# A change to a kernel

A Trainium2 kernel in Tile for eight cores. Each change is traced through the code before it is run; then its result is given, and at the end why.

## The reference

~~~python
import math
import jax, jax.numpy as jnp
from jax import lax
import numpy as np
D_MODEL = 1024
BATCH = 1
SEQ = 1024
DEPTH = 2
DEC_BATCH = 1
DEC_SEQ = 256
PAST_LEN = 128
GRID_W = 64
HEAD_DIM = 64
N_Q_HEADS = 8
N_KV_HEADS = 2
Q_PER_KV = N_Q_HEADS // N_KV_HEADS
Q_WIDTH = N_Q_HEADS * HEAD_DIM
KV_WIDTH = N_KV_HEADS * HEAD_DIM
SG_GROUPS = 8
SG_GROUP_DIM = 64
SG_WIDTH = SG_GROUPS * SG_GROUP_DIM
CHUNK = 128
Q_BLOCK = 128
D_FF = 2048
CONV_W = 3
ROPE_THETA = 10000.0
EPS = 1e-6
IN_WIDTH = Q_WIDTH + 2 * KV_WIDTH + 2 * SG_WIDTH + 2 * D_MODEL
kernel_name = "hybrid_gqa_gmlp_convffn_encoder"
def rmsnorm(x, g):
    xf = x.astype(jnp.float32)
    y = xf * lax.rsqrt(jnp.mean(xf * xf, axis=-1, keepdims=True) + EPS)
    return (y * g.astype(jnp.float32)).astype(x.dtype)
def axial_rope_tables(seq_len, dtype):
    t = jnp.arange(seq_len)
    row = (t // GRID_W).astype(jnp.float32)
    col = (t % GRID_W).astype(jnp.float32)
    half = HEAD_DIM // 2
    freq = ROPE_THETA ** (-jnp.arange(0, half, 2, dtype=jnp.float32) / half)
    ang_r = row[:, None] * freq[None, :]
    ang_c = col[:, None] * freq[None, :]
    return (jnp.cos(ang_r).astype(dtype), jnp.sin(ang_r).astype(dtype),
            jnp.cos(ang_c).astype(dtype), jnp.sin(ang_c).astype(dtype))
def _rot_half(x, cos, sin):
    x1, x2 = jnp.split(x, 2, axis=-1)
    c = cos[:, None, :]
    s = sin[:, None, :]
    return jnp.concatenate([x1 * c - x2 * s, x1 * s + x2 * c], axis=-1)
def apply_axial_rope(x, tabs):
    cr, sr, cc, sc = tabs
    xr, xc = jnp.split(x, 2, axis=-1)
    return jnp.concatenate([_rot_half(xr, cr, sr), _rot_half(xc, cc, sc)], axis=-1)
def gqa_attention(q, k, v):
    b, s, _, d = q.shape
    nb = s // Q_BLOCK
    scale = 1.0 / math.sqrt(HEAD_DIM)
    qb = q.reshape(b, nb, Q_BLOCK, N_KV_HEADS, Q_PER_KV, d).transpose(1, 0, 2, 3, 4, 5)
    def block(qblk):
        sc = jnp.einsum('bqgrd,bkgd->bgrqk', qblk, k).astype(jnp.float32) * scale
        p = jax.nn.softmax(sc, axis=-1).astype(v.dtype)
        return jnp.einsum('bgrqk,bkgd->bqgrd', p, v)
    o = lax.map(block, qb)
    return o.transpose(1, 0, 2, 3, 4, 5).reshape(b, s, Q_WIDTH)
def spatial_gating(u, vs, sg_norm_g, sg_w, sg_b):
    b, s, _ = u.shape
    n = s // CHUNK
    vs = rmsnorm(vs, sg_norm_g).reshape(b, n, CHUNK, SG_GROUPS, SG_GROUP_DIM)
    sp = jnp.einsum('gpq,bnqgc->bnpgc', sg_w, vs) + jnp.swapaxes(sg_b, 0, 1)[:, :, None]
    return (u.reshape(b, n, CHUNK, SG_GROUPS, SG_GROUP_DIM) * sp).reshape(b, s, SG_WIDTH)
def token_mixer(h, tabs, w_in, q_norm_g, k_norm_g, sg_norm_g, sg_w, sg_b,
                w_branch_a, w_branch_b, w_mix_out):
    b, s, _ = h.shape
    z = h @ w_in
    q, k, v, u, vs, ga, gb = jnp.split(z, np.cumsum(
        [Q_WIDTH, KV_WIDTH, KV_WIDTH, SG_WIDTH, SG_WIDTH, D_MODEL]).tolist(), axis=-1)
    q = rmsnorm(q.reshape(b, s, N_Q_HEADS, HEAD_DIM), q_norm_g)
    k = rmsnorm(k.reshape(b, s, N_KV_HEADS, HEAD_DIM), k_norm_g)
    v = v.reshape(b, s, N_KV_HEADS, HEAD_DIM)
    q = apply_axial_rope(q, tabs)
    k = apply_axial_rope(k, tabs)
    ya = gqa_attention(q, k, v) @ w_branch_a
    yb = spatial_gating(jax.nn.gelu(u), jax.nn.gelu(vs), sg_norm_g, sg_w, sg_b) @ w_branch_b
    m = jax.nn.sigmoid(ga) * ya + jax.nn.sigmoid(gb) * yb
    return m @ w_mix_out
def conv_ffn(h, w_up, conv_w, conv_b, w_down):
    a = h @ w_up
    s = a.shape[1]
    ap = jnp.pad(a, ((0, 0), (CONV_W // 2, CONV_W // 2), (0, 0)))
    c = ap[:, 0:s] * conv_w[0] + ap[:, 1:s + 1] * conv_w[1] + ap[:, 2:s + 2] * conv_w[2] + conv_b
    g, val = jnp.split(c, 2, axis=-1)
    return (jax.nn.gelu(g) * val) @ w_down
def trunk(x, attn_norm_g, w_in, q_norm_g, k_norm_g, sg_norm_g, sg_w, sg_b,
          w_branch_a, w_branch_b, w_mix_out, ffn_norm_g, w_up, conv_w, conv_b,
          w_down, final_norm_g):
    tabs = axial_rope_tables(x.shape[1], x.dtype)
    for l in range(DEPTH):
        x = x + token_mixer(rmsnorm(x, attn_norm_g[l]), tabs, w_in[l], q_norm_g[l],
                            k_norm_g[l], sg_norm_g[l], sg_w[l], sg_b[l],
                            w_branch_a[l], w_branch_b[l], w_mix_out[l])
        x = x + conv_ffn(rmsnorm(x, ffn_norm_g[l]), w_up[l], conv_w[l], conv_b[l], w_down[l])
    return rmsnorm(x, final_norm_g)
def setup_float32(seed: int = 0) -> dict:
    key = jax.random.key(0)
    ks = jax.random.split(key, 20)
    f32 = jnp.float32
    def nrm(k, shape, fan_in):
        return jax.random.normal(k, shape, f32) * (fan_in ** -0.5)
    def gain(k, shape):
        return 1.0 + 0.02 * jax.random.normal(k, shape, f32)
    return {
        "x_prompt": jax.random.normal(ks[0], (BATCH, SEQ, D_MODEL), f32),
        "x_sample": jax.random.normal(ks[1], (DEC_BATCH, DEC_SEQ, D_MODEL), f32),
        "attn_norm_g": gain(ks[2], (DEPTH, D_MODEL)),
        "w_in": nrm(ks[3], (DEPTH, D_MODEL, IN_WIDTH), D_MODEL),
        "q_norm_g": gain(ks[4], (DEPTH, HEAD_DIM)),
        "k_norm_g": gain(ks[5], (DEPTH, HEAD_DIM)),
        "sg_norm_g": gain(ks[6], (DEPTH, SG_WIDTH)),
        "sg_w": nrm(ks[7], (DEPTH, SG_GROUPS, CHUNK, CHUNK), CHUNK),
        "sg_b": gain(ks[8], (DEPTH, SG_GROUPS, CHUNK)),
        "w_branch_a": nrm(ks[9], (DEPTH, Q_WIDTH, D_MODEL), Q_WIDTH),
        "w_branch_b": nrm(ks[10], (DEPTH, SG_WIDTH, D_MODEL), SG_WIDTH),
        "w_mix_out": nrm(ks[11], (DEPTH, D_MODEL, D_MODEL), D_MODEL),
        "ffn_norm_g": gain(ks[12], (DEPTH, D_MODEL)),
        "w_up": nrm(ks[13], (DEPTH, D_MODEL, 2 * D_FF), D_MODEL),
        "conv_w": nrm(ks[14], (DEPTH, CONV_W, 2 * D_FF), CONV_W),
        "conv_b": 0.02 * jax.random.normal(ks[15], (DEPTH, 2 * D_FF), f32),
        "w_down": nrm(ks[16], (DEPTH, D_FF, D_MODEL), D_FF),
        "final_norm_g": gain(ks[17], (D_MODEL,)),
    }
def reference_float32(x_prompt, x_sample, attn_norm_g, w_in, q_norm_g, k_norm_g, sg_norm_g,
              sg_w, sg_b, w_branch_a, w_branch_b, w_mix_out, ffn_norm_g, w_up, conv_w,
              conv_b, w_down, final_norm_g):
    y_prompt = trunk(x_prompt, attn_norm_g, w_in, q_norm_g, k_norm_g, sg_norm_g, sg_w, sg_b,
                     w_branch_a, w_branch_b, w_mix_out, ffn_norm_g, w_up, conv_w, conv_b,
                     w_down, final_norm_g)
    y_sample = trunk(x_sample, attn_norm_g, w_in, q_norm_g, k_norm_g, sg_norm_g, sg_w, sg_b,
                     w_branch_a, w_branch_b, w_mix_out, ffn_norm_g, w_up, conv_w, conv_b,
                     w_down, final_norm_g)
    return (y_prompt, y_sample)
_drawn_inputs = setup_float32
def setup_float32(seed=0):
    import zlib
    import numpy as np
    out = dict(_drawn_inputs(seed))
    spreads = {}
    factors = {'attn_norm_g': 2.934,
     'q_norm_g': 8.0,
     'k_norm_g': 8.0,
     'sg_norm_g': 5.447,
     'sg_b': 5.84,
     'ffn_norm_g': 2.788,
     'conv_b': 2.707,
     'final_norm_g': 2.871}
    for name, (base, spread) in spreads.items():
        noise = np.random.default_rng([zlib.crc32(name.encode()), seed]).standard_normal(out[name].shape)
        drawn = base * np.exp(spread * noise) if base else spread * noise
        out[name] = __import__('jax').numpy.asarray(drawn.astype(out[name].dtype))
    for name, factor in factors.items():
        out[name] = (out[name] * factor).astype(out[name].dtype)
    return out
def setup_inputs():
    return {k: jnp.asarray(v).astype(jnp.bfloat16) for k, v in setup_float32(0).items()}
def reference(**inputs):
    out = reference_float32(**{k: v.astype(jnp.float32) for k, v in inputs.items()})
    return jax.tree.map(lambda v: v.astype(jnp.bfloat16), out)
~~~

## The kernel

This version passes the check below. Parts that the changes do not touch are left out, as marked.

~~~python
from contextlib import nullcontext
import ml_dtypes
import numpy as np
import concourse.bass as bass
from concourse import mybir
from concourse.kernels.custom_comms.mesh import tile_mesh_allgather_device
BF = mybir.dt.bfloat16
F16 = mybir.dt.float16
F32 = mybir.dt.float32
I32 = mybir.dt.int32
ACT = mybir.ActivationFunctionType
ALU = mybir.AluOpType
AX = mybir.AxisListType
GROUPS = [list(range(8))]
CORES = ("core_a", "core_b", "hbm")
C = 160
EPS = 1e-6
JA = 10
S0 = 34
NL = 6
def input_shard_spec():
    return {
        "x_prompt": (None, CORES, None),
        "x_sample": (None, CORES, None),
    }
# ... lines 26 to 41 left out
def part(a, h):
    st = a.ap[-1][0]
    head = [list(d) for d in a.ap[:-1]]
    if h == 0:
        return bass.AP(a.tensor, a.offset + S0 * st, head + [[st, C - 2 * S0]])
    return bass.AP(a.tensor, a.offset, head + [[(C - S0) * st, 2], [st, S0]])
def swap_index(m):
    return m - m % 32 + (m % 32 + 16) % 32
def kernel(tc, ins, outs):
# ... lines 51 to 60 left out
    tok4_np = np.tile(np.eye(32, dtype=np.float32), (4, 4)) / 512
# ... lines 62 to 64 left out
    with (
# ... lines 66 to 72 left out
        tc.tile_pool(name="dp", bufs=1, space=bass.MemoryType.DRAM) as dp,
    ):
# ... lines 75 to 78 left out
        def after(i, *prev):
            for p in prev:
                tc.add_manual_dep(i.ins, (p.ins if hasattr(p.ins, "name") else p).name, order_dep, reason="order")
            return i
        def traced(engine, word=""):
            for i in reversed(nc.cur_bb.bb.instructions):
                if i.engine == engine and word in type(i).__name__ + str(i.name):
                    return i
        def wload(dst, src):
            i = nc.sync.dma_start(dst, src).ins
            if len(wq) >= 3:
                tc.add_manual_dep(i, wq[-3].name, sync_dep, reason="weight queue depth")
            wq.append(i)
        def W(src):
            t = wp.tile([128, src.shape[1], src.shape[2]], BF, tag="w", name="w")
            k = src.shape[1]
            n = 2 if k * src.shape[2] > 2048 else 1
            for a in range(n):
                sl = slice(a * k // n, (a + 1) * k // n)
                wload(t[:, sl], src[:, sl])
            return t
        def pa_(name, shape=None, dt=F32):
            return pA.tile(shape or [128, 512], dt, tag="a", name=name)
        def ps_(name, shape=None):
            return pS.tile(shape or [128, 512], F32, tag="s", name=name)
        def pt_(name, shape, dt=F32):
            return pT.tile(shape, dt, tag="t", name=name)
        xp = ap.tile([128, 1024], BF, tag="y", name="xp")
        xs = ap.tile([32, 1024], BF, tag="ys", name="xs")
        nc.sync.dma_start(xp[:], ins["x_prompt"][0])
        nc.sync.dma_start(xs[:], ins["x_sample"][0])
        cst = cp.tile([128, 640], BF, name="cst")
        nc.scalar.dma_start(cst[:], consts_d[:])
        pra = cp.tile([16, 128], BF, name="pra")
        nc.scalar.dma_start(pra[:], ins["attn_norm_g"].rearrange("l (t p) -> (l t) p", p=128))
        onesd = cp.tile([128, 128], BF, name="onesd")
        nc.gpsimd.memset(onesd[:], 1.0 / 1024)
        epst = cp.tile([128, 1], F32, name="epst")
        nc.gpsimd.memset(epst[:], EPS)
        pr = ap.tile([128, 3, 128], BF, tag="vsn", name="pr", bufs=2)
# ... lines 119 to 125 left out
        rope = ap.tile([128, 2, C], F32, tag="uT", name="rope", bufs=2)
# ... lines 127 to 133 left out
        sgw = ap.tile([128, 2, 8, 128], BF, tag="fT", name="sgw")
        sgg = cp.tile([128, 2, 512], BF, name="sgg")
        sgb = cp.tile([2, 2, 4, 128], BF, name="sgb")
        sgg4 = cp.tile([128, 2, 128], BF, name="sgg4")
        tok4 = cp.tile([128, 128], F32, name="tok4")
        def sg_loads():
            for l in range(2):
                nc.sync.dma_start(
                    sgg4[:, l],
                    ins["sg_norm_g"][l].rearrange("(c f) -> c f", c=4).unsqueeze(1).to_broadcast([4, 32, 128]),
                )
                nc.sync.dma_start(sgg[:, l], ins["sg_norm_g"][l : l + 1, :].to_broadcast([128, 512]))
                nc.sync.dma_start(sgw[:, l], ins["sg_w"][l].rearrange("g (a b) q -> (g a) b q", a=16))
                nc.sync.dma_start(sgb[:, l], ins["sg_b"][l].rearrange("(i h) p -> h i p", h=2))
# ... lines 148 to 151 left out
        permh = cp.tile([128, 128], F16, name="permh")
        nones = cp.tile([128, 128], BF, name="nones")
        nc.gpsimd.memset(nones[:], -1.0)
        mpads = []
        for i in range(2):
            mp = cp.tile([128, 128], BF, name=f"mpad{i}")
# ... lines 158 to 160 left out
        x = [cp.tile([128, 8, w], F32, name=f"x{w}") for w in (C - 2 * S0, 2 * S0)]
        oT = cp.tile([128, 4, C], BF, name="oT")
        ybT = cp.tile([128, 4, C], BF, name="ybT")
        recv = {}
        for l in range(2):
            for pc, nj in ((0, JA), (1, 16 - JA)):
                rv = cp.tile([128, 10, 8 * nj], F16, name=f"recv{l}{pc}")
# ... lines 168 to 172 left out
        ga = cp.tile([128, 16], F32, name="ga")
        par = cp.tile([128, 3, 128], F32, name="par")
        parb = cp.tile([128, 4], BF, name="parb")
        gsw = cp.tile([128, 4], F32, name="gsw")
        parf = par[:].rearrange("p a b -> p (a b)")
        ropes = {}
        def g_attn(l, t):
            return ga[:, l * 8 + t : l * 8 + t + 1]
        def g_ffn(l, t):
            return parf[:, 16 + l * 8 + t : 17 + l * 8 + t]
        def g_fin(t):
            return parf[:, 32 + t : 33 + t]
        def c_b(l, t):
            return parf[:, 64 + l * 32 + t : 65 + l * 32 + t]
        def c_w(l, w, t):
            i = 128 + l * 96 + w * 32 + t
            return parf[:, i : i + 1]
        def par_setup_a():
            ptp = pt_("ptp", [128, 128], BF)
            nc.tensor.transpose(ptp[:], pr[:, 0, :], identb)
            nc.vector.tensor_copy(par[:, 0, :], ptp[:])
            nc.vector.tensor_copy(parb[:], par[:, 0, 0:4])
        def par_setup_b():
            pg = pt_("pg", [128, 4])
            mm(pg[:], permb, parb[:], start=True, stop=True)
            nc.vector.tensor_copy(gsw[:], pg[:])
            rope_tab(0, "k", 2)
        def rope_tab(l, nm, o):
            if True:
                if True:
                    tb = cp.tile([128, 2, C], F32, name=f"rope_{nm}{l}")
                    eng = nc.vector if l == 0 and nm == "k" else nc.gpsimd
                    eng.tensor_scalar(tb[:, 0, :], rope[:, 0, :], par[:, 0, o + l : o + l + 1], None, ALU.mult)
                    eng.tensor_scalar(tb[:, 1, :], rope[:, 1, :], gsw[:, o + l : o + l + 1], None, ALU.mult)
                    ropes[nm, l] = tb
        def par_setup_c():
            ptp = pt_("ptpc", [128, 2, 128], BF)
            for i in range(2):
                nc.tensor.transpose(ptp[:, i, :], pr[:, 1 + i, :], identb)
            nc.vector.tensor_copy(par[:, 1:3, :], ptp[:])
        sgT = cp.tile([128, 2, 8, 128], BF, name="sgT")
        sgTs = cp.tile([128, 2, 8, 32], BF, name="sgTs")
        sgbs = cp.tile([2, 2, 4, 32], BF, name="sgbs")
        def sg_setup(l):
            ptg = pt_("ptg", [128, 8, 128], BF)
            for b in range(8):
                nc.tensor.transpose(ptg[:, b, :], sgw[:, l, b, :], identb)
            nc.vector.tensor_copy(
                sgT[:, l].rearrange("q g (a b) -> q b g a", b=8),
                ptg[:].rearrange("q b (g a) -> q b g a", g=8),
            )
            nc.vector.tensor_copy(sgTs[:, l], sgT[:, l, :, bass.ds(soff, 32)])
            nc.vector.tensor_copy(sgbs[:, l], sgb[:, l, :, bass.ds(soff, 32)])
        def rstd_from(ps, out):
            nc.scalar.activation(out, ps, ACT.Ln, bias=epst[:])
            nc.scalar.activation(out, out, ACT.Exp, scale=-0.5)
        WID = (C - 2 * S0, 2 * S0)
        def half_shape(h, n=None):
            lead = [128] if n is None else [128, n]
            return lead + [WID[h]]
        def like(a, h):
            return a if h == 0 else a.rearrange("p (a b) -> p a b", a=2)
        class Norm:
            def __init__(self):
                self.sq = [tp.tile(half_shape(h, 8), BF, tag=f"sq{h}", name="sq", bufs=1) for h in range(2)]
                self.ps, self.cnt = [None, None], [0, 0]
            def square(self, t0, t1, h):
                nc.scalar.activation(self.sq[h][:, t0:t1, :], x[h][:, t0:t1, :], ACT.Square)
            def add(self, t0, t1, h):
                if self.ps[h] is None:
                    self.ps[h] = pt_("psn", half_shape(h))
                for t in range(t0, t1):
                    mm(self.ps[h][:], onesd[:], self.sq[h][:, t, :], start=self.cnt[h] == 0, stop=self.cnt[h] == 7)
                    self.cnt[h] += 1
            def rstd(self, h):
                rs = tp.tile(half_shape(h), F32, tag=f"rs{h}", name="rs", bufs=1)
                rstd_from(self.ps[h][:], rs[:])
                return rs
        def scale(dst, gain, rs, h):
            for t in range(8):
                d = dst(t)
                sh = (lambda a: a) if len(d.shape) == 2 else (lambda a: like(a, h))
                nc.vector.scalar_tensor_tensor(d, sh(x[h][:, t, :]), gain(t), sh(rs[:]), ALU.mult, ALU.mult)
        def newton(ss, out, scale):
            m = tp.tile([128, 4], F32, tag="nw", name="nw")
            a, b = m[:, 0:1], m[:, 1:2]
            eng = nc.gpsimd
            eng.tensor_scalar(a, ss, scale, EPS, ALU.mult, ALU.add)
            eng.tensor_scalar(out.bitcast(I32), a.bitcast(I32), -0.5, float(0x5F3759DF), ALU.mult, ALU.add)
            for _ in range(2):
                eng.tensor_tensor(b, out, out, ALU.mult)
                eng.tensor_tensor(b, b, a, ALU.mult)
                eng.tensor_scalar(b, b, -0.5, 1.5, ALU.mult, ALU.add)
                eng.tensor_tensor(out, out, b, ALU.mult)
        def layer(l, begin):
            w_in = ins["w_in"][l].rearrange("(t p) c -> p t c", p=128)
            w_kv = W(w_in[:, :, 512:768])
            w_u = W(w_in[:, :, 768:1280])
# ... lines 271 to 275 left out
            w_g += [W(w_in[:, :, 1792 + 512 * i : 2304 + 512 * i]) for i in (3, 0, 1)]
            w_b = W(ins["w_branch_b"][l].rearrange("(t p) c -> p t c", p=128))
            w_a = wp.tile([128, 4, 1024], BF, tag="w", name="w")
            for e in range(2):
                wload(
                    w_a[e * 64 : e * 64 + 64],
                    ins["w_branch_a"][l, e * 256 : e * 256 + 256, :].rearrange("(i d) c -> d i c", i=4),
                )
            mixd = ins["w_mix_out"][l].rearrange("(t p) c -> p t c", p=128)
            w_m = [W(mixd[:, 4 * i : 4 * i + 4, :]) for i in range(2)]
            upd = ins["w_up"][l].rearrange("(t p) c -> p t c", p=128)
            dnd = ins["w_down"][l].rearrange("(t p) c -> p t c", p=128)
            w_ug, w_uv = [], []
            for i in range(4):
# ... lines 290 to 292 left out
            h = ap.tile([128, 8, C], F16, tag="h", name="h")
            def colT(w, ct, k=8, src=None, name="ps", out=None):
                if out is None:
                    out = pa_(name)[:, 0:C]
                src = h if src is None else src
                for t in range(k):
                    mm(out, w[:, t, ct : ct + 128], src[:, t, :], start=t == 0, stop=t == k - 1)
                return out
            send = ap.tile([128, C + 130], F16, tag="send", name="send", bufs=2)
            sends = ap.tile([128, 258], BF, tag="sends", name="sends", bufs=2)
            kv = ap.tile([128, 8, C + 130], F16, tag="kv", name="kv", bufs=2)
            sendv = send[:, C : C + 130].rearrange("p (g d) -> p g d", g=2)
            nc.gpsimd.memset(sends[:, 128:258], 0.0)
            sendsv = sends[0:32, 128:258].rearrange("p (g d) -> p g d", g=2)
            nc.gpsimd.memset(sendv[:, :, 64:65], 1.0)
            nc.gpsimd.memset(sendsv[:, :, 64:65], 1.0)
            psk = pa_("psk")
            u3 = ps_("u3", [128, 3, C])
            u4 = pa_("u4", [128, C])
            def first(hf, mid=None):
                for t in range(8):
                    if mid is not None and t == 4:
                        mid()
                    mm(part(psk[:, 0:C], hf), w_kv[:, t, 0:128], part(h[:, t, :], hf), start=t == 0, stop=t == 7, skip_group_check=True)
                    for i in range(3):
                        mm(part(u3[:, i, :], hf), w_u[:, t, i * 128 : i * 128 + 128], part(h[:, t, :], hf), start=t == 0 and i == 0 and hf == 0, stop=t == 7, skip_group_check=True)
                    mm(part(u4[:], hf), w_u[:, t, 384:512], part(h[:, t, :], hf), start=t == 0, stop=t == 7, skip_group_check=True)
            begin(lambda t, hf: part(h[:, t, :], hf), lambda t: g_attn(l, t), first)
            psv = pa_("psv")
            for t in range(8):
                mm(psv[:, 0:128], h[:, t, 0:128], w_kv[:, t, 128:256], start=t == 0, stop=t == 7)
            sqk = tp.tile([128, C], BF, tag="sqk", name="sqk", bufs=1)
            kraw = tp.tile([128, C], F16, tag="kraw", name="kraw", bufs=1)
# ... lines 326 to 328 left out
            def q_mms(b):
                q2 = ps_("q2", [128, 2, C])
                for ii in range(2):
                    i = 2 * b + ii
                    for t in range(8):
                        for e in range(2):
                            mm(
# ... lines 336 to 339 left out
                                stop=t == 7,
                                skip_group_check=True,
                            )
                return q2
            if l == 0:
                nc.vector.tensor_copy(tok4[:], cst[:, 512:640])
# ... lines 346 to 349 left out
            psm = pt_("psm", [128, C])
            mm(psm[:], blk, sqk[:], start=True, stop=True)
            psw = pt_("psw", [128, C])
            mm(psw[:], permh[:], kraw[:], start=True, stop=True)
            rk = tp.tile([128, C], F32, tag="rk", name="rk", bufs=1)
            rstd_from(psm[:], rk[:])
            t1 = tp.tile([128, C], F32, tag="t1k", name="t1", bufs=1)
            t2 = tp.tile([128, C], F32, tag="t2k", name="t2", bufs=1)
            nc.gpsimd.tensor_tensor(t1[:], kraw[:], ropes["k", l][:, 0, :], ALU.mult)
            nc.vector.tensor_tensor(t2[:], psw[:], ropes["k", l][:, 1, :], ALU.mult)
            nc.vector.tensor_tensor(t2[:], t1[:], t2[:], ALU.add)
            nc.vector.tensor_tensor(send[:, 0:C], t2[:], rk[:], ALU.mult)
            tile_mesh_allgather_device(tc, kv[:], send[:], "R p f -> S p R f", replica_groups=GROUPS)
            q2s.append(q_mms(1))
# ... lines 364 to 368 left out
            qT = ap.tile([128, 4, C], F16, tag="qT", name="qT", bufs=2)
            def q_norm(b):
                q2v = q2s[b][:].rearrange("p a b -> p (a b)")
                sqq = tp.tile([128, 2 * C], BF, tag="sqq", name="sqq")
                nc.scalar.activation(sqq[:], q2v, ACT.Square)
                pm2 = pa_("pm2", [128, 2 * C])
                mm(pm2[:], blk, sqq[:], start=True, stop=True)
                rq = tp.tile([128, 2 * C], F32, tag="rq", name="rq")
                rstd_from(pm2[:], rq[:])
                qn = tp.tile([128, 2, C], F16, tag="qn", name="qn")
                nc.vector.tensor_tensor(qn[:].rearrange("p a b -> p (a b)"), q2v, rq[:], ALU.mult)
                return qn
            def q_rope(b, qn):
                pw2 = pa_("pw2", [128, 2, C])
                mm(pw2[:], permh[:], qn[:], start=True, stop=True)
                t1 = tp.tile([128, 2, C], F32, tag="t1", name="t1q", bufs=1)
                t2 = tp.tile([128, 2, C], F32, tag="t2", name="t2q", bufs=1)
                cb = ropes["q", l][:, 0:1, :].to_broadcast([128, 2, C])
                sb2 = ropes["q", l][:, 1:2, :].to_broadcast([128, 2, C])
                nc.gpsimd.tensor_tensor(t1[:], qn[:], cb, ALU.mult)
                nc.vector.tensor_tensor(t2[:], pw2[:], sb2, ALU.mult)
                nc.vector.tensor_tensor(qT[:, 2 * b : 2 * b + 2, :], t1[:], t2[:], ALU.add)
            qn0 = q_norm(0)
            psv2 = pt_("psv2", [32, 128])
# ... lines 393 to 396 left out
            uT = ap.tile([128, 4, C], BF, tag="uT", name="uT", bufs=2)
            def vs_mms(c0, n):
                ps = pa_("psvn")
                for t in range(8):
                    mm(ps[0:n, :], h[:, t, c0 : c0 + n], w_vs[:, t, :], start=t == 0, stop=t == 7)
                return ps
            def vs_norm(ps, dst):
                vg = tp.tile([128, 512], F32, tag="vg", name="vg", bufs=1)
                tc.keep_in_program_order(nc.scalar.activation(vg[:], ps[:], ACT.Gelu_apprx_tanh))
                jk = tp.tile([128, 512], BF, tag="jk", name="jk", bufs=1)
                ss = tp.tile([128, 2], F32, tag="ss", name="ss")
                tc.keep_in_program_order(nc.scalar.activation(jk[:], vg[:], ACT.Square, accum_out=ss[:, 0:1]))
                nc.gpsimd.tensor_tensor(vg[:], vg[:], sgg[:, l], ALU.mult)
                newton(ss[:, 0:1], ss[:, 1:2], 1.0 / 512)
                nc.gpsimd.tensor_scalar(dst, vg[:], ss[:, 1:2], None, ALU.mult)
            def vs_sample():
                ps = pa_("psvs", [128, 128])
                for t in range(8):
                    for c in range(4):
                        mm(ps[c * 32 : c * 32 + 32, :], h[:, t, 128:160], w_vs[:, t, c * 128 : c * 128 + 128], start=t == 0, stop=t == 7, tile_position=(0, c * 32), skip_group_check=True)
                vg = tp.tile([128, 128], F32, tag="vg4", name="vg4", bufs=1)
                tc.keep_in_program_order(nc.scalar.activation(vg[:], ps[:], ACT.Gelu_apprx_tanh))
                jk = tp.tile([128, 512], BF, tag="jk", name="jk", bufs=1)
                ss = tp.tile([128, 3], F32, tag="ss4", name="ss4")
                tc.keep_in_program_order(nc.scalar.activation(jk[:, 0:128], vg[:], ACT.Square, accum_out=ss[:, 0:1]))
                nc.gpsimd.tensor_tensor(vg[:], vg[:], sgg4[:, l], ALU.mult)
                return vg, ss
            def vs_sample2(vg, ss):
                pss = pt_("pss", [128, 1])
                mm(pss[:], tok4[:], ss[:, 0:1], start=True, stop=True)
                nc.vector.tensor_copy(ss[:, 2:3], pss[:])
                newton(ss[:, 2:3], ss[:, 1:2], 1.0)
                nc.gpsimd.tensor_scalar(sends[:, 0:128], vg[:], ss[:, 1:2], None, ALU.mult)
            vsn = ap.tile([128, 512], BF, tag="vsn", name="vsn", bufs=2)
            vs4 = vs_sample()
            q_rope(0, qn0)
            tc.keep_in_program_order(nc.scalar.activation(uT[:, 0:3, :], u3[:], ACT.Gelu_apprx_tanh))
            tc.keep_in_program_order(nc.scalar.activation(uT[:, 3, :], u4[:], ACT.Gelu_apprx_tanh))
            vss = ap.tile([128, 512], BF, tag="vss", name="vss", bufs=2)
            v_s = ap.tile([128, 2, 130], BF, tag="v_s", name="v_s", bufs=2)
            tg = ap.tile([128, 16, C], BF, tag="tg", name="tg")
            def gates(j0, n):
                pg = pa_("psg", [128, 3, C])
                for j in range(n):
                    colT(w_g[(j0 + j) // 4], ((j0 + j) % 4) * 128, out=pg[:, j, :])
                nc.scalar.activation(tg[:, j0 : j0 + n, :], pg[:, 0:n, :], ACT.Tanh, scale=0.5)
            def spatial(vsrc, wsg, bias, c0, n):
                ps = pa_("pssp", [128, 4, n])
                mm(ps[:], sel, bias, start=True, stop=False, skip_group_check=True)
                for i in range(4):
                    for hf in range(2):
                        g = 2 * i + hf
                        mm(ps[hf * 64 : hf * 64 + 64, i, :], vsrc[:, g * 64 : g * 64 + 64], wsg[:, g, :], start=False, stop=True, skip_group_check=True)
                nc.vector.tensor_tensor(ybT[:, :, c0 : c0 + n], ps[:], uT[:, :, c0 : c0 + n], ALU.mult)
            half = [slice(0, 64), slice(64, 128)]
            class Unit:
                def __init__(self, n, i):
                    self.n, self.i = n, i
                    self.q = qs if i is None else qT[:, i, 0:128]
                    self.nk = 2 if i is None else 8
                    self.nb = 1 if i is None else 2
                    self.mxp = tp.tile([128, 2, 2], F32, tag="mxp", name="mxp")
                def scores(self, bs):
                    for b in bs:
                        for e in range(2):
                            S = ps_("S")
                            if self.i is None:
                                mm(S[:, 0:256], qs[half[e], :], ks[half[e], :], start=True, stop=True)
                                nc.vector.tensor_reduce(self.mxp[:, e, 0:1], S[:, 0:256], AX.X, ALU.max)
                            else:
                                mm(S[:], self.q[half[e], :], kv[half[e], 4 * b : 4 * b + 4, 0:128], start=True, stop=True)
                                nc.vector.tensor_reduce(self.mxp[:, e, b : b + 1], S[:], AX.X, ALU.max)
                def rowmax(self):
                    mp = mpads[self.n % 2]
                    nc.vector.tensor_reduce(mp[:, 0:128:64], self.mxp[:, :, 0 : self.nb], AX.X, ALU.max)
                    pm = pt_("pmt", [128, 128], BF)
                    nc.tensor.transpose(pm[:], mp[:], identb)
                    self.mrow = tp.tile([128, 128], BF, tag="mrow", name="mrow")
                    nc.scalar.copy(self.mrow[:], pm[:])
                    self.PT = tp.tile([128, 2, 8, 128], BF, tag="PT", name="PT")
                def probs(self, b):
                    nk = min(4, self.nk)
                    STs = [pa_("ST", [128, nk, 128]) for _ in range(2)]
                    for e in range(2):
                        mm(STs[e][:], nones[half[e], :], self.mrow[half[e], :].unsqueeze(1).to_broadcast([64, nk, 128]), start=True, stop=False, skip_group_check=True)
                    for k in range(nk):
                        for e in range(2):
                            kk = ks[half[e], k * 128 : k * 128 + 128] if self.i is None else kv[half[e], 4 * b + k, 0:128]
                            mm(STs[e][:, k, :], kk, self.q[half[e], :], start=False, stop=True, skip_group_check=True)
                    for e in range(2):
                        nc.scalar.activation(self.PT[:, e, 4 * b : 4 * b + nk, :], STs[e][:], ACT.Exp, scale=0.125)
                def values(self):
                    self.av = pt_("av", [128, 2, 65])
                    for b in range(self.nb):
                        for e in range(2):
                            for kt in range(4 * b, min(4 * b + 4, self.nk)):
                                v = v_s[:, kt, e * 65 : e * 65 + 65] if self.i is None else kv[:, kt, C + e * 65 : C + e * 65 + 65]
                                mm(self.av[:, e, :], self.PT[:, e, kt, :], v, start=kt == 0 and e == 0, stop=kt == self.nk - 1, skip_group_check=True)
                    rc = tp.tile([128, 2], F32, tag="rc", name="rc")
                    nc.vector.reciprocal(rc[:], self.av[:, :, 64])
                    self.on = tp.tile([128, 2, 64], BF, tag="on", name="on")
                    nc.vector.tensor_tensor(self.on[:], self.av[:, :, 0:64], rc[:].unsqueeze(2).to_broadcast([128, 2, 64]), ALU.mult)
                def out(self):
                    po = pt_("po", [128, 128], BF)
                    nc.tensor.transpose(po[:], self.on[:].rearrange("p a b -> p (a b)"), identb)
                    if self.i is None:
                        nc.scalar.copy(oT[:, :, 128:160], po[:].rearrange("p (a b) -> p a b", a=4))
                    else:
                        nc.scalar.copy(oT[:, self.i, 0:128], po[:])
            mT = ap.tile([128, 8, C], BF, tag="mT", name="mT")
            mb = ap.tile([128, 8, C], F32, tag="fT", name="mb")
            def branch_b(t):
                pb = colT(w_b, t * 128, k=4, src=ybT, name="pb")
                nc.vector.scalar_tensor_tensor(mb[:, t, :], tg[:, t, :], 1.0, pb, ALU.add, ALU.mult)
            order = [0, 1, 2, 3, None]
            units = []
            pvs = vs_mms(0, 128)
            vs_norm(pvs, vsn[:])
            tc.keep_in_program_order(nc.scalar.preload_act_table_set("exp_and_others"))
            q_rope(1, qn1)
            vs_sample2(*vs4)
            gath = dp.tile([256, 4, 258], BF, name=f"gath{l}")
            tile_mesh_allgather_device(tc, gath[:], sends[:], "R (c t) f -> S (R t) c f", sizes={"c": 4}, replica_groups=GROUPS)
            nc.gpsimd.dma_start(v_s[:], gath[:, 0, 128:258].rearrange("(k p) f -> p k f", k=2))
            nc.gpsimd.dma_start(vss[:].rearrange("p (c f) -> p c f", c=4), gath[bass.ds((pid_g // 4) * 128, 128), :, 0:128])
            ks = ap.tile([128, 256], F16, tag="ks", name="ks")
            nc.gpsimd.tensor_copy(ks[:].rearrange("p (r c) -> p r c", r=8), kv[:, :, 128:160])
            qs = ap.tile([128, 128], F16, tag="qs", name="qs")
            nc.gpsimd.tensor_copy(qs[:].rearrange("p (i c) -> p i c", i=4), qT[:, :, 128:160])
            for n in range(7):
# ... lines 527 to 532 left out
                if 1 <= n < 6:
                    units[n - 1].rowmax()
                if n == 1 and l == 0:
                    sg_setup(0)
                if n >= 2:
# ... lines 538 to 549 left out
                if 1 <= n < 6:
                    units[n - 1].probs(0)
                if 1 <= n < 5 and order[n] is not None:
                    units[n].scores([1])
                if n >= 2:
                    units[n - 2].out()
                if 1 <= n < 6 and order[n - 1] is not None:
                    units[n - 1].probs(1)
                if n == 2:
                    spatial(vsn, sgT[:, l], sgb[:, l], 0, 128)
                    if l == 0:
                        sg_setup(1)
# ... lines 562 to 569 left out
            for t in range(8):
                pa = colT(w_a, t * 128, k=4, src=oT, name="pa")
                ma = tp.tile([128, C], F32, tag="ma", name="ma")
# ... lines 573 to 576 left out
            def sums(name, h, o0, o1, pool):
                return (pool.tile(half_shape(h, o1 - o0), F32, tag="a" if pool is pA else "s", name=name), o0, o1, h)
            def acc(g, wt, src, k, first, last):
                t, o0, o1, h = g
                for o in range(o0, o1):
                    mm(like(t[:, o - o0, :], h), wt[:, o * 128 : o * 128 + 128], part(src[:, k, :], h), start=first and o == o0, stop=last, skip_group_check=True)
            def mixk(g, ks_):
                t, o0, o1, h = g
                for k in ks_:
                    acc(g, w_m[k // 4][:, k % 4, :], mT, k, k == 0, k == 7)
            def mix_out(g, urgent=False):
                with tc.high_priority() if urgent else nullcontext():
                    mix_out_(g)
            def mix_out_(g):
                t, o0, o1, h = g
                xv = x[h][:, o0:o1, :]
                nc.vector.scalar_tensor_tensor(xv, t[:], 0.5, xv, ALU.mult, ALU.add)
                norm.square(o0, o1, h)
# ... lines 595 to 601 left out
            h2 = ap.tile([128, 8, C], F16, tag="h", name="h2")
# ... lines 603 to 615 left out
            fT = ap.tile([128, 16, C], BF, tag="fT", name="fT")
            EA = ap.tile([128, 3, 4, 2, JA], F16, tag="EA", name="EA", bufs=2)
            EB = ap.tile([128, 3, 4, 2, 16 - JA], F16, tag="EB", name="EB", bufs=2)
            cc = {}
            banks = {}
            def up_tile(k):
                j = k // 2
                key = (j, k % 2 if j == 15 else 0)
                if key not in banks:
                    pool = "TSSSAAAT"[j % 8]
                    shape = [128, 512]
                    banks[key] = pt_("psu", shape) if pool == "T" else ps_("psu") if pool == "S" else pa_("psu")
                return banks[key][:, (k % 2) * C : (k % 2) * C + C]
            def up_mm(ps, k, t):
                j, w = k // 2, (w_ug, w_uv)[k % 2]
                mm(ps, w[j // 4][:, t, (j % 4) * 128 : (j % 4) * 128 + 128], h2[:, t, :], start=t == 0, stop=t == 7, skip_group_check=True)
            acts = {}
            def up_out(j):
# ... lines 634 to 636 left out
                def begin_(hf):
                    c1 = tp.tile([128, C], F32, tag=f"c1{hf}", name="c1")
                    nc.scalar.activation(c1[:], pss[hf], ACT.Identity, bias=c_b(l, hf * 16 + j), scale=c_w(l, 1, hf * 16 + j))
                    c1s.append(c1)
                def edges(hf, n):
                    p = pss[hf]
                    for w0, e0, col, gap in ((1, 0, 0, 128), (0, 1, 126, 32)):
                        i = nc.scalar.copy(
                            E[:, w0 : w0 + 2, e0:4:2, hf : hf + n, jj].rearrange("p w e h -> p h e w"),
                            bass.AP(p.tensor, p.offset + col, [list(p.ap[0]), [C, n], [gap, 2], [1, 2]]),
                        )
                    acts["edges", j] = i
                def taps(hf):
                    ps, c1, ft = pss[hf], c1s[hf], hf * 16 + j
                    nc.vector.scalar_tensor_tensor(c1[:, 1:C], ps[:, 0 : C - 1], c_w(l, 0, ft), c1[:, 1:C], ALU.mult, ALU.add)
                    c3 = tp.tile([128, C], BF, tag=f"c3{hf}", name="c3")
                    nc.vector.scalar_tensor_tensor(c3[:, 0 : C - 1], ps[:, 1:C], c_w(l, 2, ft), c1[:, 0 : C - 1], ALU.mult, ALU.add)
                    c3s.append(c3)
# ... lines 655 to 666 left out
                gl = tp.tile([128, C], BF, tag="gl", name="gl")
                acts["gelu", j] = nc.scalar.activation(gl[:, 0:n], c3s[0][:, 0:n], ACT.Gelu_apprx_tanh)
                acts["mul", j] = (nc.gpsimd if j < 14 else nc.vector).tensor_tensor(fT[:, j, 0:n], gl[:, 0:n], c3s[1][:, 0:n], ALU.mult)
            def exchange(pc, E):
                tile_mesh_allgather_device(tc, recv[l, pc][:, 1:9, :], E[:, 1].rearrange("p e h j -> p (e h j)"), "R p f -> S p R f", replica_groups=GROUPS)
            def patch(pc, E, nj, j0):
                eng, pid = (nc.gpsimd, pid_g) if pc == 0 else (nc.vector, pid_v)
                rv = recv[l, pc][:].rearrange("p r (e f) -> p r e f", e=4)
                for wsl, e0, off, se in ((0, 0, pid, 1), (2, 1, pid + 2, 0)):
                    acts["copy", pc] = eng.tensor_copy(
                        E[:, wsl, e0:4:2].rearrange("p e h j -> p e (h j)"),
                        rv[:, bass.ds(off, 1), se:4:2, :].rearrange("p o e f -> p (o e) f"),
                    )
                ce = tp.tile([128, 3, 4, 2, nj], F32, tag=f"ce{pc}", name="ce", bufs=1)
                for w in (1, 0, 2):
                    i = 128 + l * 96 + w * 32
                    wv = parf[:, i : i + 32].rearrange("p (h j) -> p h j", h=2)[:, :, j0 : j0 + nj]
                    eng.tensor_tensor(ce[:, w], E[:, w], wv.unsqueeze(1).to_broadcast([128, 4, 2, nj]), ALU.mult)
                i = 64 + l * 32
                bv = parf[:, i : i + 32].rearrange("p (h j) -> p h j", h=2)[:, :, j0 : j0 + nj]
                eng.tensor_tensor(ce[:, 1], ce[:, 1], bv.unsqueeze(1).to_broadcast([128, 4, 2, nj]), ALU.add)
                eng.tensor_tensor(ce[:, 0], ce[:, 0], ce[:, 2], ALU.add)
                acts["sum", pc] = eng.tensor_tensor(ce[:, 0], ce[:, 0], ce[:, 1], ALU.add)
                ge = tp.tile([128, 4, nj], F32, tag=f"ge{pc}", name="ge", bufs=1)
                g = nc.scalar.activation(ge[:], ce[:, 0, :, 0, :], ACT.Gelu_apprx_tanh)
                def finish():
                    for e0, c0, c1, st in ((0, 0, 129, 128), (1, 127, 160, 32)):
                        acts["fin", pc, e0] = eng.tensor_tensor(
                            fT[:, j0 : j0 + nj, c0:c1:st].rearrange("p j e -> p e j"),
                            ge[:, e0:4:2, :],
                            ce[:, 0, e0:4:2, 1, :],
                            ALU.mult,
                        )
                return g, finish
            lead = [up_tile(k) for k in range(NL)]
            def up_lead(hf):
                for t in range(8):
                    if hf == 0 and t == 4:
                        norm.add(6, 8, 1)
                    for k in range(NL):
                        w = (w_ug, w_uv)[k % 2]
                        j = k // 2
                        mm(part(lead[k], hf), w[j // 4][:, t, (j % 4) * 128 : (j % 4) * 128 + 128], part(h2[:, t, :], hf), start=t == 0 and hf == 0 and k % 2 == 0, stop=t == 7, skip_group_check=True)
            up_lead(0)
            scale(lambda t: part(h2[:, t, :], 1), lambda t: g_ffn(l, t), norm.rstd(1), 1)
            tc.keep_in_program_order(nc.scalar.preload_act_table_set("gelu_apprx_tanh_and_others"))
            up_lead(1)
            for j in range(NL // 2):
                up_out(j)
            for j in range(NL // 2, 16):
                for k in (2 * j, 2 * j + 1):
                    ps = up_tile(k)
                    for t in range(8):
                        up_mm(ps, k, t)
                up_out(j)
                if j == JA - 1:
                    exchange(0, EA)
                if j == 11:
                    g0_, fin0 = patch(0, EA, JA, 0)
                if j == 12:
                    after(acts["mul", 12], acts["sum", 0])
            after(g0_, acts["edges", 15])
            exchange(1, EB)
            trig = traced(mybir.EngineType.Pool)
            fin0()
            after(acts["fin", 0, 0], trig)
            def dnk(g, ks_):
                for k in ks_:
                    acc(g, w_dn[k // 4][:, k % 4, :], fT, k, k == 0, k == 15)
            def dn_out(g, urgent=False):
                with tc.high_priority() if urgent else nullcontext():
                    dn_out_(g)
            def dn_out_(g):
                t, o0, o1, h = g
                xv = x[h][:, o0:o1, :]
                nc.vector.tensor_tensor(xv, t[:], xv, ALU.add)
                norm.square(o0, o1, h)
            norm = Norm()
            g0, g1 = sums("dn0", 0, 0, 4, pS), sums("dn1", 0, 4, 8, pS)
            dnk(g0, range(14))
            dnk(g1, range(14))
            dnk(g0, range(14, 16))
            dn_out(g0)
            dnk(g1, range(14, 16))
            dn_out(g1)
            gs = [sums("dn2", 1, 0, 3, pS), sums("dn3", 1, 3, 6, pA), sums("dn4", 1, 6, 7, pA), sums("dn5", 1, 7, 8, pA)]
            dnk(gs[0], range(JA))
            norm.add(0, 8, 0)
            dnk(gs[1], range(JA))
            dnk(gs[2], range(JA))
            dnk(gs[3], range(JA))
            def begin(dst, gain, first, between=None):
                g1_, fin1 = patch(1, EB, 16 - JA, JA)
                fin1()
                after(g1_, g0_, acts["gelu", 15])
                pre = after(nc.scalar.preload_act_table_set("natural_log_exp_and_others"), g1_)
                with tc.issue_after(pre.ins):
                    rs = norm.rstd(0)
                with tc.issue_after(acts["fin", 1, 1].ins):
                    scale(lambda t: dst(t, 0), gain, rs, 0)
                for n, g in enumerate(gs):
                    dnk(g, range(JA, 16))
                    dn_out(g, True)
                    if n == 0 and between is not None:
                        between()
                norm.add(0, 6, 1)
                first(0, lambda: norm.add(6, 8, 1))
                scale(lambda t: dst(t, 1), gain, norm.rstd(1), 1)
                first(1)
            return begin
        with tc.manual_schedule(engines={mybir.EngineType.PE}):
            norm = Norm()
            for src, n, c0 in ((xp, 128, 0), (xs, 32, 128)):
                ptx = pa_("ptx", [128, 8, n], BF)
                for t in range(8):
                    nc.tensor.transpose(ptx[:, t, :], src[:, t * 128 : (t + 1) * 128], identb[0:n, 0:n])
                for hf, d0, s0, w in ((0, 0, S0, C - 2 * S0), (1, 0, 0, S0), (1, S0, C - S0, S0 - 32)) if n == 128 else ((1, 2 * S0 - 32, 0, 32),):
                    nc.scalar.activation(norm.sq[hf][:, :, d0 : d0 + w], ptx[:, :, s0 : s0 + w], ACT.Square)
                    nc.vector.tensor_copy(x[hf][:, :, d0 : d0 + w], ptx[:, :, s0 : s0 + w])
            pga = pt_("pga", [128, 16], BF)
            nc.tensor.transpose(pga[:], pra[:], identb[0:16, 0:16])
            nc.vector.tensor_copy(ga[:], pga[:])
            nc.vector.tensor_copy(permh[:], permb)
            norm.add(0, 8, 0)
            pw = pa_("pw")
            for _ in range(4):
                mm(pw[:], onesd[:], cst[:, 0:512], start=True, stop=True)
            norm.add(0, 8, 1)
            def begin0(dst, gain, first):
                for hf in range(2):
                    scale(lambda t: dst(t, hf), gain, norm.rstd(hf), hf)
                    first(hf)
            begin = begin0
            for l in range(2):
                begin = layer(l, begin)
            yT = [ap.tile(half_shape(hf, 8), BF, tag=("mT", "tg")[hf], name=f"yT{hf}") for hf in range(2)]
# ... lines 803 to 806 left out
            def emit(hf):
                n = WID[hf]
                y = ap.tile([n, 1024], BF, tag=("y", "ys")[hf], name="y")
                for c in range(2):
                    pty = pt_("pty", [n, 4, 128], BF)
                    for t in range(4):
                        src = yT[hf][:, 4 * c + t]
                        nc.tensor.transpose(pty[:, t, :], src, identb)
                    nc.vector.tensor_copy(y[:, c * 512 : c * 512 + 512].rearrange("p (a b) -> p a b", a=4), pty[:])
                    ya = wp.tile([n, 8, 512], BF, tag="w", name="ya")
                    tile_mesh_allgather_device(tc, ya[:], y[:, c * 512 : c * 512 + 512], "R p f -> S p R f", replica_groups=GROUPS)
                    for p0, np_, r0 in rows[hf]:
                        if r0 is None:
                            o = outs[1][0].rearrange("(r p) f -> p r f", r=8)[:, :, c * 512 : c * 512 + 512]
                        else:
                            o = outs[0][0].rearrange("(r p) f -> p r f", r=8)[r0 : r0 + np_, :, c * 512 : c * 512 + 512]
                        nc.sync.dma_start(o, ya[p0 : p0 + np_])
            def last(hf, mid=None):
                if mid is not None:
                    mid()
                if hf == 1:
                    emit(1)
            begin(lambda t, hf: yT[hf][:, t], g_fin, last, lambda: emit(0))
~~~

## The check

Each version is built for the chip and then run in the instruction-level simulator with its race detector on. The run must end, and the outputs must be finite and agree with the reference within bounds. A version can fail by a data race, a semaphore race, a deadlock, NaN or inf, wrong values, a read of memory that it has not written, or a refusal by the build. The simulator fills memory that was never written with NaN and refuses most reads of bytes that still belong to an earlier tile. Tile gives a tile its slot at its first write; tiles of one tag take their slots in the order in which the code first writes them, while other ready work may be reordered; a deadlock over slots is found when the kernel is built.

## Change 1, to the kernel above

~~~diff
--- before.py
+++ after.py
@@ -248,11 +248,14 @@
                 rs = tp.tile(half_shape(h), F32, tag=f"rs{h}", name="rs", bufs=1)
                 rstd_from(self.ps[h][:], rs[:])
                 return rs
-        def scale(dst, gain, rs, h):
-            for t in range(8):
+        def scale(dst, gain, rs, h, ts=range(8), prev=None):
+            for t in ts:
                 d = dst(t)
                 sh = (lambda a: a) if len(d.shape) == 2 else (lambda a: like(a, h))
-                nc.vector.scalar_tensor_tensor(d, sh(x[h][:, t, :]), gain(t), sh(rs[:]), ALU.mult, ALU.mult)
+                i = nc.vector.scalar_tensor_tensor(d, sh(x[h][:, t, :]), gain(t), sh(rs[:]), ALU.mult, ALU.mult)
+                if prev is not None:
+                    prev = after(i, prev)
+            return prev
         def newton(ss, out, scale):
             m = tp.tile([128, 4], F32, tag="nw", name="nw")
             a, b = m[:, 0:1], m[:, 1:2]
@@ -311,8 +314,8 @@
             u4 = pa_("u4", [128, C])
             def first(hf, mid=None):
                 for t in range(8):
-                    if mid is not None and t == 4:
-                        mid()
+                    if mid is not None:
+                        mid(t)
                     mm(part(psk[:, 0:C], hf), w_kv[:, t, 0:128], part(h[:, t, :], hf), start=t == 0, stop=t == 7, skip_group_check=True)
                     for i in range(3):
                         mm(part(u3[:, i, :], hf), w_u[:, t, i * 128 : i * 128 + 128], part(h[:, t, :], hf), start=t == 0 and i == 0 and hf == 0, stop=t == 7, skip_group_check=True)
@@ -429,6 +432,8 @@
                 nc.gpsimd.tensor_scalar(sends[:, 0:128], vg[:], ss[:, 1:2], None, ALU.mult)
             vsn = ap.tile([128, 512], BF, tag="vsn", name="vsn", bufs=2)
             vs4 = vs_sample()
+            pvs = vs_mms(0, 128)
+            vs_norm(pvs, vsn[:])
             q_rope(0, qn0)
             tc.keep_in_program_order(nc.scalar.activation(uT[:, 0:3, :], u3[:], ACT.Gelu_apprx_tanh))
             tc.keep_in_program_order(nc.scalar.activation(uT[:, 3, :], u4[:], ACT.Gelu_apprx_tanh))
@@ -510,8 +515,6 @@
                 nc.vector.scalar_tensor_tensor(mb[:, t, :], tg[:, t, :], 1.0, pb, ALU.add, ALU.mult)
             order = [0, 1, 2, 3, None]
             units = []
-            pvs = vs_mms(0, 128)
-            vs_norm(pvs, vsn[:])
             tc.keep_in_program_order(nc.scalar.preload_act_table_set("exp_and_others"))
             q_rope(1, qn1)
             vs_sample2(*vs4)
@@ -725,22 +728,26 @@
                     g0_, fin0 = patch(0, EA, JA, 0)
                 if j == 12:
                     after(acts["mul", 12], acts["sum", 0])
+                if j == 13:
+                    after(acts["mul", 13], acts["mul", 12])
             after(g0_, acts["edges", 15])
             exchange(1, EB)
             trig = traced(mybir.EngineType.Pool)
             fin0()
             after(acts["fin", 0, 0], trig)
+            after(acts["fin", 0, 1], trig)
             def dnk(g, ks_):
                 for k in ks_:
                     acc(g, w_dn[k // 4][:, k % 4, :], fT, k, k == 0, k == 15)
             def dn_out(g, urgent=False):
                 with tc.high_priority() if urgent else nullcontext():
-                    dn_out_(g)
+                    return dn_out_(g)
             def dn_out_(g):
                 t, o0, o1, h = g
                 xv = x[h][:, o0:o1, :]
-                nc.vector.tensor_tensor(xv, t[:], xv, ALU.add)
+                i = nc.vector.tensor_tensor(xv, t[:], xv, ALU.add)
                 norm.square(o0, o1, h)
+                return i
             norm = Norm()
             g0, g1 = sums("dn0", 0, 0, 4, pS), sums("dn1", 0, 4, 8, pS)
             dnk(g0, range(14))
@@ -762,15 +769,17 @@
                 pre = after(nc.scalar.preload_act_table_set("natural_log_exp_and_others"), g1_)
                 with tc.issue_after(pre.ins):
                     rs = norm.rstd(0)
-                with tc.issue_after(acts["fin", 1, 1].ins):
-                    scale(lambda t: dst(t, 0), gain, rs, 0)
+                prev = acts["fin", 1, 1]
                 for n, g in enumerate(gs):
                     dnk(g, range(JA, 16))
-                    dn_out(g, True)
+                    prev = after(dn_out(g), prev)
+                    if n == 1:
+                        prev = scale(lambda t: dst(t, 0), gain, rs, 0, range(3), prev)
+                    if n == 3:
+                        scale(lambda t: dst(t, 0), gain, rs, 0, range(3, 8), prev)
                     if n == 0 and between is not None:
                         between()
-                norm.add(0, 6, 1)
-                first(0, lambda: norm.add(6, 8, 1))
+                first(0, lambda t: {3: lambda: norm.add(0, 6, 1), 6: lambda: norm.add(6, 8, 1)}.get(t, lambda: None)())
                 scale(lambda t: dst(t, 1), gain, norm.rstd(1), 1)
                 first(1)
             return begin
@@ -823,7 +832,8 @@
                         nc.sync.dma_start(o, ya[p0 : p0 + np_])
             def last(hf, mid=None):
                 if mid is not None:
-                    mid()
+                    for t in range(8):
+                        mid(t)
                 if hf == 1:
                     emit(1)
             begin(lambda t, hf: yT[hf][:, t], g_fin, last, lambda: emit(0))
~~~

### Trace

1. The hunks in order.
 - `scale` gains `ts` and `prev`, and chains its vector instructions by `after`. It touches `x[h]`, `rs` and the destination columns.
 - `first` calls `mid(t)` on all eight trips instead of once at `t == 4`.
 - `pvs = vs_mms(0, 128)` and `vs_norm(pvs, vsn[:])` move ahead of `q_rope(0, qn0)`. They touch tags "a", "vg", "jk", "ss", "nw" and "vsn".
 - The old site of those two lines is removed.
 - In the up loop, `mul 13` is ordered after `mul 12`. `fin 0,1` is ordered after `trig`. `dn_out` returns its add.
 - In `begin`, `issue_after(fin 1,1)` around `scale` goes. Adds and scales form a chain, with `scale` on `range(3)` at n == 1 and on `range(3, 8)` at n == 3. `norm.add(0, 6, 1)` moves into `first(0, ...)`.
 - `last` calls `mid(t)` for t in 0..7.

2. `scale` helper. With `prev=None`, `after` is never called, so the calls for `hf == 1` and in `begin0` issue the same eight instructions as before. With `prev` given, `after(i, prev)` returns `i`, so the chain t=0→1→2 is built and `prev` comes back as the last instruction. The value is an instruction object of the same kind as the `acts` entries, because both come from engine calls. `range(3)` plus `range(3, 8)` covers t = 0..7 exactly once. No column is lost.

3. Moved `vs_norm`. Does `vsn` or `pvs` lack a slot or an input? `vs_mms` reads `h` and `w_vs`, both of which `vs_sample` reads just before. `sgg[:, l]` is written in the same loop of `sg_loads` as `sgg4[:, l]`, which `vs_sample` reads earlier, so its writer is traced already. `vsn` is declared on the line above `vs4`.
 The "jk" tile (same tag) is still taken first by `vs_sample`, then by `vs_norm`. "nw" is still taken by `vs_norm` before `vs_sample2`.

4. Tag "a" around the move. The order of first writes becomes psvs, psvn, then pw2 from `q_rope(0)`. `u4` stays held until `nc.scalar.activation(uT[:, 3, :], u4[:], ...)`, now behind the gelu and Square of `vs_norm` on ScalarE. Can `pvs` wait on `u4`? The pool's depth is left out. The pattern `"TSSSAAAT"` keeps three A banks in use per round, which suggests three. Then `u4`, `psvs` and `pvs` fit together, with `psk` and `psv` drained earlier. `pw2` needs the bank of `psvs`, freed by the gelu in `vs_sample`, which is ahead in ScalarE order. The Trainium skill's VectorE and ScalarE pages give nothing that forbids it. No cycle is visible, although the unseen lines between leave this inferred.

5. Pool orders. `acts["mul", 13]` runs on `nc.gpsimd`, since 13 < 14, as does `acts["mul", 12]`. Both are traced by the time the edge is added, and program order agrees with it. `trig` is taken before `fin0()`, so `after(acts["fin", 0, 1], trig)` points backward to an earlier Pool instruction. `trig` needs `EB`, filled by the ScalarE edge copies, and none of those needs `fin 0,1`. No cycle.

6. `mid(t)` in `first`. The lambda looks t up in `{3: ..., 6: ...}`. t=0, 1, 2, 4, 5 and 7 run the empty lambda; t=3 runs `norm.add(0, 6, 1)` and t=6 runs `norm.add(6, 8, 1)`. The count goes 0..7, so start falls on the first matmul and stop on the last. `sq[1]` is written by the four `dn_out` calls traced before. `norm.rstd(1)` follows `first(0, ...)`, after both. In `last`, the eight calls give the same two adds. `first(1)` passes no `mid`. Closed.

7. The chain for layer 0 handing over to layer 1. `prev = acts["fin", 1, 1]` exists because `fin1()` ran above. The trips are:
 - n=0: add of gs[0], columns 0..2.
 - n=1: add of gs[1], then scale t=0..2.
 - n=2: add of gs[2].
 - n=3: add of gs[3], then scale t=3..7.

 `scale` reads `x[0]`, which `dn_out(g0)` and `dn_out(g1)` finished earlier, and `rs`, written by `norm.rstd(0)`. The consumer, `first(0, ...)`, is traced after the loop, so all of `h[:, t, part 0]` has its writer before its read. `between` is None here. Sound.

8. The final use: `begin(lambda t, hf: yT[hf][:, t], g_fin, last, lambda: emit(0))`. Here `between` is `emit(0)`. Where does it run against the writers of `yT[0]`? Trip n=0 executes `dnk`, `prev = after(dn_out(g), prev)`, then skips `if n == 1` and `if n == 3`, and then takes `if n == 0 and between is not None: between()`. So `emit(0)` is traced on trip 0. Previously all eight scale instructions were traced before the loop.

9. What `emit(0)` reads. `src = yT[hf][:, 4 * c + t]` with hf=0, c=0..1 and t=0..3 covers `yT[0][:, 0]` to `yT[0][:, 7]`. `nc.tensor.transpose(pty[:, t, :], src, identb)` consumes each. Could another line fill `yT[0]` first? The only printed writer is `dst(t, 0)` inside `scale`: t=0..2 on trip n=1 and t=3..7 on trip n=3, both after trip 0. Lines 803 to 806 are left out. They stand where `rows` would be defined, before `begin` runs; the values come from the final `x` and `rs`, which do not exist there.

10. Could scheduling repair this? Dependencies follow traced accesses, so the transposes come before the writes and the writes become write-after-read on them. PE also runs under `tc.manual_schedule`, keeping its order. Nothing moves the write ahead. `yT0` carries tag "mT", and a tile gets its slot at its first write, which has not happened when the transposes are reached. The read touches a tile with no written bytes, or bytes left by `mT` of layer 1. The same lack could appear as a slot wait that never ends if the builder holds the transpose until the write allocates, since the write waits for the transpose.

11. Weighing. Steps 2 to 7 leave only an inferred bank count in step 4. Steps 8 to 10 give a fault certain on every schedule: `emit(0)` reads all eight columns of `yT[0]` before `scale` writes any. The forecast is a failure as a read of a tile not yet written, with a build-time deadlock as the lesser alternative.

Verdict before the run: it reads memory that it has not written, or goes out of bounds (chance of passing: 3 in 100).

### Result

The version gave wrong values.

~~~text
AssertionError: relative error 6.170418e+00 > 2e-2
assert 6.170417656663637 < 0.02
~~~

## Trying a fix

Steps 8 and 9 found it: `emit(0)` on trip `n == 0` precedes every printed write of `yT[0]`, which explains the relative error 6.170418 against 2e-2. The message names no output. `between()` belongs on trip 3, after `range(3, 8)`; earlier trips leave columns 3 to 7 unwritten.

~~~diff
--- before.py
+++ after.py
@@ -778,5 +778,5 @@
                     if n == 3:
                         scale(lambda t: dst(t, 0), gain, rs, 0, range(3, 8), prev)
-                    if n == 0 and between is not None:
+                    if n == 3 and between is not None:
                         between()
                 first(0, lambda t: {3: lambda: norm.add(0, 6, 1), 6: lambda: norm.add(6, 8, 1)}.get(t, lambda: None)())
~~~

On trip 3, `scale` for columns 3 to 7 stands before `between()`, and columns 0 to 2 were written on trip 1, so all transposes follow their writers. The split chain stays. Both `pty` tiles still precede the `psn` tile, and `ya` now comes after the last `w_dn` read in program order, which eases its slots. The remaining risk is a second fault hidden by the stale columns, or one in left-out lines; it weighs little. Chance of passing: 88 in 100.

The patched version passed the check.

The pass confirms that `emit(0)` needed to stand behind both `scale` calls on part 0, and nothing else in change 1 fails the check. The patch cures the fault and keeps the split chain. It gives up the place of the gathers of `emit(0)` among the trips: the last three `dnk` calls now precede its transposes. The line after the loop would serve too. The patched version was not run on a chip.

## Why change 1 failed

The rule that decides the case is how Tile orders accesses: dependencies follow traced order, so a read traced before a write gets the older contents. Before the change the whole `scale(lambda t: dst(t, 0), gain, rs, 0)` stood before the loop over `gs`, and that protected the call of `between()` on trip 0. Between the layers `between` is None, so only the output is hit. A chip would be harmed too, by the code's own order (not run).

The trace in hindsight. Steps 8 and 9 found the place: `if n == 0 and between is not None: between()` before any `scale` into `yT[0]`. The error is in step 11, the kind of failure. Step 10 left three outcomes open: unwritten bytes, bytes left by `mT` of layer 1, or a slot wait. Step 11 then chose a read of a tile not yet written, with deadlock as the lesser alternative, and never weighed a read that returns finite bytes. `yT0` reuses tag "mT", where layer 1 put finite bf16 values, so plain wrong values were a live outcome and deserved ranking. By the check's stated rules a refusal was a fair guess, and the message contradicts it without showing why.

Step 4's "suggests three" infers a pool depth from `"TSSSAAAT"`, which fixes no depth; the patched version keeps the move of `vs_norm` and meets no slot cycle in the build. Step 1 leaves out that `dn_out(g, True)` became `dn_out(g)`, which drops `tc.high_priority()` around the adds; the patched version keeps that and passes. No second fault was named, and the runs showed none.

To carry over. When a block of writes is moved into later trips of a loop, look for callbacks such as `between` that run on an earlier trip and read the same tile, and check each caller that passes one.
